# A change to a kernel

A Trainium2 kernel in Tile. Each change is traced through the code before it is run; then its result is given, and at the end why.

## The inputs

From the reference program:

~~~python
D_MODEL = 1024
BATCH = 1
SEQ = 512
DEPTH = 1
MEM_LEN = 256
HEAD_DIM = 64
N_MIXERS = 4
MIX_W = 256
Q_BLOCK = 128
NSA_HEADS = 4
NSA_KV_HEADS = 2
NSA_GROUP = NSA_HEADS // NSA_KV_HEADS
CMP_LEN = 32
CMP_STRIDE = 16
CMP_HID = 256
SEL_BLOCK = 64
SEL_TOPK = 8
WINDOW = 512
FORCE_SCORE = 1e4
SB_HEADS = 4
RNN_W = 256
RNN_BLOCKS = 4
RNN_BW = RNN_W // RNN_BLOCKS
CONV_W = 4
LRU_C = 8.0
MLA_HEADS = 4
MLA_Q_RANK = 192
MLA_KV_RANK = 128
MLA_NOPE = 64
MLA_ROPE = 32
MLA_V = 64
ROPE_THETA = 10000.0
X_HEADS = 4
X_HEAD_DIM = 128
N_GROUPS = 4
EXPERTS_PER_GROUP = 8
N_EXPERTS = N_GROUPS * EXPERTS_PER_GROUP
TOPK_IN_GROUP = 2
D_EXPERT = 512
EXPERT_CHUNK = 256
DN_ALPHA = (2.0 * DEPTH) ** 0.25
DN_BETA = (8.0 * DEPTH) ** -0.25
LN_EPS = 1e-5
RMS_EPS = 1e-6
IN_OFFSETS = tuple(int(o) for o in np.concatenate([[0], np.cumsum(IN_SPLITS)[:-1]]))
N_IN = sum(IN_SPLITS)
kernel_name = 'hybrid_nsa_sb_rglru_mla_hmoe_deepnorm'
~~~

The reference program's inputs, by name, type and shape:

~~~text
x: float32 [1, 512, 1024]
mem: float32 [1, 256, 1024]
w_in: float32 [1, 1024, 6764]
nsa_cmp_pos: float32 [1, 2, 32, 64]
nsa_cmp_w1: float32 [1, 2, 2048, 256]
nsa_cmp_w2: float32 [1, 2, 256, 64]
rnn_conv_w: float32 [1, 4, 256]
rnn_conv_b: float32 [1, 256]
rnn_ga_w: float32 [1, 4, 64, 64]
rnn_ga_b: float32 [1, 256]
rnn_gx_w: float32 [1, 4, 64, 64]
rnn_gx_b: float32 [1, 256]
rnn_lambda: float32 [1, 256]
mla_q_norm: float32 [1, 192]
mla_kv_norm: float32 [1, 128]
mla_w_uq: float32 [1, 192, 384]
mla_w_ukv: float32 [1, 128, 512]
w_branch: float32 [1, 4, 256, 1024]
w_out: float32 [1, 1024, 1024]
ln1_g: float32 [1, 1024]
ln1_b: float32 [1, 1024]
x_wq: float32 [1, 1024, 512]
x_wkv: float32 [1, 1024, 1024]
x_wo: float32 [1, 512, 1024]
ln2_g: float32 [1, 1024]
ln2_b: float32 [1, 1024]
moe_rg_w: float32 [1, 1024, 4]
moe_rg_b: float32 [1, 4]
moe_re_w: float32 [1, 1024, 32]
moe_re_b: float32 [1, 32]
moe_w_gu: float32 [1, 32, 1024, 1024]
moe_w_down: float32 [1, 32, 512, 1024]
ln3_g: float32 [1, 1024]
ln3_b: float32 [1, 1024]
~~~

## The kernel

This version passes the check below. Parts that the changes do not touch are left out, as marked.

~~~python
from contextlib import ExitStack
import numpy as np
import concourse.bass as bass
import concourse.bacc as bacc
import concourse.tile as tile
from concourse import mybir
from concourse.bass_utils import run_bass_kernel_spmd
F32 = mybir.dt.float32
F32R = mybir.dt.float32r
BF16 = mybir.dt.bfloat16
I32 = mybir.dt.int32
U32 = mybir.dt.uint32
AF = mybir.ActivationFunctionType
ALU = mybir.AluOpType
AX = mybir.AxisListType
PSUM = bass.MemoryType.PSUM
S = 512
D = 1024
NT = 4
NK = 8
E = 32
ALPHA = 2.0 ** 0.25
NEG = -1.0e30
SLOT = 64
SHARED = ((0, 0), (0, 1))
RW = 40
RING = 9, 2, 8, 10, 2
EARLY = 3
IN_BUFS = 23
S_BUFS = 8
SW = 520
BR_BUFS = 4
_W = (256, 128, 128, 128, 128, 128, 128, 12, 256, 256, 256, 256, 256, 192, 128, 32, 4096)
_O = np.concatenate([[0], np.cumsum(_W)[:-1]]).astype(int)
(O_AQ, O_AKC, O_AVC, O_AKS, O_AVS, O_AKW, O_AVW, O_AG, O_BQ, O_BK, O_BV, O_CX, O_CG, O_DCQ, O_DCKV,
 O_DKR, O_MG) = [int(o) for o in _O]
N_IN = int(sum(_W))
T_KC, T_VC, T_Q0, T_Q1, T_KS, T_KW, T_MIX, T_BQ0, T_BQ1, T_BK0, T_BK1, T_CKV, T_CQ, T_X0, T_X1, T_G0, T_G1 = range(17)
def _r(a, n):
    return np.arange(a, a + n)
_TILES = [
    _r(O_AKC, 128), _r(O_AVC, 128), _r(O_AQ, 128), _r(O_AQ + 128, 128), _r(O_AKS, 128), _r(O_AKW, 128),
    np.concatenate([_r(O_DCQ + 128, 64), _r(O_DKR, 32), _r(O_AG, 12), np.full(20, N_IN)]),
    _r(O_BQ, 128), _r(O_BQ + 128, 128), _r(O_BK, 128), _r(O_BK + 128, 128),
    _r(O_DCKV, 128), _r(O_DCQ, 128),
    _r(O_CX, 128), _r(O_CX + 128, 128), _r(O_CG, 128), _r(O_CG + 128, 128),
]
_C_IDENT = 0
_C_ALIBI = 128
_C_CAUSAL = _C_ALIBI + 512
_C_SB1 = _C_CAUSAL + 512
_C_SB0 = _C_SB1 + 128
_C_END = _C_SB0 + 128
_C_CMP = _C_END
_C_ROPE = _C_CMP + 512
_C_PERM = _C_ROPE + 512
_C_ALL = _C_PERM + 128
_M_IOTA = 0
_M_IDX = 0
_M_GRP = 256
_M_END = _M_GRP + 32
_M_TRI = _M_END
_M_ALL = _M_TRI + 128
_P_CONVW = 0
_P_CONVB = 8
_P_GAB = 10
_P_GXB = 12
_P_LAM = 14
_P_QN = 16
_P_KVN = 18
_P_POS = 19
_P_W2 = 51
_P_END = _P_W2 + 256
# ... lines 74 to 105 left out
def _ktiles(w, n):
    k, c = w.shape
    return np.ascontiguousarray(w.reshape(k // 128, 128, c // n, n).transpose(2, 1, 0, 3))
def _prep(inp):
# ... lines 110 to 151 left out
    w = np.zeros((128, 2, 2, 128), f)
    for o, n in enumerate(("rnn_ga_w", "rnn_gx_w")):
        for i in range(4):
            t, s = divmod(i, 2)
# ... lines 156 to 169 left out
def f32(ap):
    return ap.bitcast(F32)
class K:
    def __init__(self, tc, a, dbg=None):
        self.tc, self.nc, self.a, self.dbg = tc, tc.nc, a, dbg or {}
        self.n = 0
    def t(self, pool, shape, dt=F32, tag=None, bufs=None):
        self.n += 1
        kw = {} if bufs is None else {"bufs": bufs}
        return pool.tile(shape, dt, tag=tag, name=f"{tag}_{self.n}", **kw)
    def pool(self, st, name, bufs=1, **kw):
        return st.enter_context(self.tc.tile_pool(name=name, bufs=bufs, **kw))
    def dump(self, name, ap):
        if name in self.dbg:
            self.nc.sync.dma_start(self.dbg[name], ap)
    def raw(self, src, wp=None):
        t = self.t(wp or self.wp, [128, 1024], F32, "raw", 3)
        self.nc.sync.dma_start(t, src)
        return t
    def split(self, h, l, src):
        self.nc.scalar.activation(h, src, AF.Copy)
        self.nc.vector.tensor_tensor(l, src, f32(h), op=ALU.subtract)
    def wsplit(self, src, pool=False, r=None, wp=None):
        r = self.raw(src, wp) if r is None else r
        h = self.t(wp or self.wp, [128, 1024], F32R, "wh", 2 if wp is None else 3)
        l = self.t(wp or self.wp, [128, 1024], F32R, "wl", 2 if wp is None else 3)
        self.nc.scalar.activation(h, r, AF.Copy)
        (self.nc.gpsimd if pool else self.nc.vector).tensor_tensor(l, r, f32(h), op=ALU.subtract)
        return h, l
    def recip(self, t):
        for i in range(0, t.shape[1], 128):
            self.nc.vector.reciprocal(t[:, i:i + 128], t[:, i:i + 128])
    def mm(self, out, lhsT, rhs, start, stop):
        self.nc.tensor.matmul(out, lhsT, rhs, start=start, stop=stop, skip_group_check=True)
    def mm3(self, out, pairs, start=True, stop=True):
        n = len(pairs)
        for s in range(3):
            for i, (lh, ll, rh, rl) in enumerate(pairs):
                self.mm(out, ll if s == 2 else lh, rl if s == 1 else rh, start and s == 0 and i == 0,
                        stop and s == 2 and i == n - 1)
    def build(self):
        with ExitStack() as st:
            self.base = self.pool(st, "base")
            self.ident = self.t(self.base, [128, 128], F32, "ident")
            self.wp = self.pool(st, "wp")
            self.front()
            self.right = self.pool(st, "right", side="right")
            self.engines = {e.engine for e in (self.nc.tensor, self.nc.vector, self.nc.scalar)}
            with ExitStack() as order:
                self.mid(st, order)
                self.moe(st, order)
    def front(self):
        nc, a = self.nc, self.a
# ... lines 223 to 271 left out
    def cc(self, o, n):
        return self.cst[:, o - 128:o - 128 + n]
    def pp(self, o, n=1):
        return self.prm[:, o:o + n]
    def first_loads(self):
# ... lines 277 to 280 left out
        def weight(i, half):
            r, h, l = [z[:, 512 * half:512 * half + 512] for z in w[i]]
            nc.sync.dma_start(r, a["winf"][(T_KC, T_VC)[i]][:, 512 * half:512 * half + 512])
            nc.scalar.activation(h, r, AF.Copy)
            (nc.gpsimd if i else nc.vector).tensor_tensor(l, r, f32(h), op=ALU.subtract)
        def column(k):
            r = self.t(self.ip, [128, 512], F32, "in", IN_BUFS)
            nc.sync.dma_start(r, a["xT"][k])
            self.split(self.XH[:, k, :], self.XL[:, k, :], r)
# ... lines 290 to 296 left out
        weight(1, 1)
        for k in range(4, NK):
            column(k)
        return w, self.raw(a["winf"][T_Q0])
    def first_proj(self, w):
        ps = [self.t(self.ps, [128, 512], F32, "mm", 3) for _ in range(2)]
        for i in range(2):
            for k in range(NK):
                _, h, l = [z[:, 128 * k:128 * k + 128] for z in w[i]]
                for s, (x, y) in enumerate(((h, self.XH), (h, self.XL), (l, self.XH))):
                    self.mm(ps[i], x, y[:, k, :], k == 0 and s == 0, k == NK - 1 and s == 2)
        return ps
    def proj(self, t, r=None):
        h, l = self.wsplit(self.a["winf"][t], r=r)
        ps = self.t(self.ps, [128, 512], F32, "mm", 3)
        self.mm3(ps, [(h[:, 128 * k:128 * k + 128], l[:, 128 * k:128 * k + 128], self.XH[:, k, :], self.XL[:, k, :])
                      for k in range(NK)])
        return ps
    def copy_out(self, ps, tag=None, bufs=None):
        t = self.t(self.ip, [128, 512], F32, tag, bufs) if tag else self.t(self.fp, [128, SW], F32, "S", S_BUFS)[:, :512]
        self.nc.scalar.activation(t, ps, AF.Copy)
        return t
    def stack_q(self, ps, scales=(1.0, 1.0)):
        nc = self.nc
        out = []
        for i in range(2):
            own, oth = slice(64 * i, 64 * i + 64), slice(64 - 64 * i, 128 - 64 * i)
            s = self.t(self.ip, [128, 512], F32R, "in", IN_BUFS)
            nc.scalar.activation(s[own], ps[own], AF.Copy, scale=scales[i])
            nc.vector.scalar_tensor_tensor(s[oth], ps[own], scales[i], f32(s[own]), op0=ALU.mult, op1=ALU.subtract)
            out.append(s)
        return out
    def stack_k(self, ps):
        nc = self.nc
        out = []
        for i in range(2):
            own, oth = slice(64 * i, 64 * i + 64), slice(64 - 64 * i, 128 - 64 * i)
            kh = self.t(self.ip, [128, 512], F32R, "in", IN_BUFS)
            kl = self.t(self.ip, [128, 512], F32R, "in", IN_BUFS)
            nc.scalar.activation(kh[own], ps[own], AF.Copy)
            nc.vector.tensor_tensor(kl[own], ps[own], f32(kh[own]), op=ALU.subtract)
            nc.scalar.activation(kh[oth], f32(kh[own]), AF.Copy)
            nc.vector.tensor_copy(kl[oth], f32(kl[own]))
            out.append((kh, kl))
        return out
    def nsa_gates(self):
        nc = self.nc
        p = self.t(self.ps, [128, 512], F32, "t", 2)
        for q in range(NT):
            nc.tensor.transpose(p[:, 128 * q:128 * q + 128], self.tmix[:, 128 * q:128 * q + 128], self.ident)
        g = self.t(self.cp, [128, 4, 12], F32, "g12")
        nc.scalar.activation(g, p.rearrange("p (q c) -> p q c", c=128)[:, :, 96:108], AF.Tanh, scale=0.5)
        nc.vector.tensor_scalar(g, g, 0.5, 0.5, op0=ALU.mult, op1=ALU.add)
        self.g12 = g
    def values(self):
        acc = [self.t(self.ps, [128, 512], F32, "mm", 3) for _ in range(3)] + [self.t(self.ps, [128, 512], F32, "o", 1)]
        for c in range(4):
            h, l = self.wsplit(self.a["wv"][c])
            for q in range(NT):
                self.mm3(acc[q], [(self.XH[:, 2 * c + i, 128 * q:128 * q + 128], self.XL[:, 2 * c + i, 128 * q:128 * q + 128],
                                   h[:, 512 * i:512 * i + 512], l[:, 512 * i:512 * i + 512]) for i in range(2)],
                         start=c == 0, stop=c == 3)
        self.v = []
        for q in range(NT):
            t = self.t(self.ip, [128, 512], F32, "in", IN_BUFS)
            self.nc.scalar.activation(t, acc[q], AF.Copy)
            self.v.append(t)
    def gelu2(self, x, n):
        nc = self.nc
        s = self.stile()[:, :n]
        nc.scalar.activation(s, x, AF.Square)
        nc.vector.tensor_scalar(s, s, 0.044715, 1.0, op0=ALU.mult, op1=ALU.add)
        nc.vector.tensor_tensor(s, s, x, op=ALU.mult)
        nc.scalar.activation(s, s, AF.Tanh, scale=float(np.sqrt(2.0 / np.pi)))
        nc.vector.scalar_tensor_tensor(s, s, 1.0, x, op0=ALU.add, op1=ALU.mult)
        return s
    def stile(self):
        return self.t(self.fp, [128, SW], F32, "S", S_BUFS)
# ... lines 375 to 417 left out
        pt = self.t(self.ps, [128, 512], F32, "t", 2)
        for k in range(2):
            nc.tensor.transpose(pt[:, 128 * k:128 * k + 128], hid[:, 128 * k:128 * k + 128], self.ident)
        hT = self.stile()[:, :256].rearrange("p (k c) -> p k c", c=128)
# ... lines 422 to 463 left out
        pt = self.t(self.ps, [128, 512], F32, "t", 2)
# ... lines 465 to 486 left out
    def softmax(self, score, bias, scale, gate=None):
        nc, fp = self.nc, self.fp
        sm = self.t(fp, [128, 2, 4], F32, "sm", 4)
        tiles = []
# ... lines 491 to 507 left out
    def score64(self, qs, kh, kl):
        def f(q):
            n = max(256, 128 * (q + 1))
            ps = self.t(self.ps, [128, 512], F32, "s", 2)
            for i, k in enumerate((kh, kl)):
                self.mm(ps[:, :n], qs[:, 128 * q:128 * q + 128], k[:, :n], i == 0, i == 1)
            return ps
        return f
    def pv(self, o, half, pts, vcol, start, stop):
        for kt, p in pts:
            self.mm(o[64 * half:64 * half + 64, 128 * kt:512], self.v[kt][:, vcol:vcol + 64], p,
                    start and kt == 0, stop and kt == NT - 1)
    def branch(self, o):
        h = self.t(self.fp, [128, 512], F32R, "brh", BR_BUFS)
        l = self.t(self.fp, [128, 512], F32R, "brl", BR_BUFS)
        self.split(h, l, o)
        return h, l
# ... lines 525 to 538 left out
    def sb_proj(self):
        qs = self.stack_q(self.proj(T_BQ0)) + self.stack_q(self.proj(T_BQ1))
        ks = self.stack_k(self.proj(T_BK0)) + self.stack_k(self.proj(T_BK1))
        return qs, ks
# ... lines 543 to 573 left out
        nc, fp, ip, ps = self.nc, self.fp, self.ip, self.ps
# ... lines 575 to 660 left out
                def score(q, qh=qh, ql=ql, kh=khs[h], kl=kls[h]):
                    n = max(256, 128 * (q + 1))
                    sp = self.t(ps, [128, 512], F32, "s", 2)
                    tk = slice(128 * q, 128 * q + 128)
                    self.mm3(sp[:, :n], [(qh[0:96, tk], ql[0:96, tk], kh[0:96, :n], kl[0:96, :n])])
                    return sp
# ... lines 667 to 776 left out
    def mixed(self, mix):
        nc = self.nc
        self.XH = self.t(self.base, [128, 8, 512], F32R, "XH")
        self.XL = self.t(self.base, [128, 8, 512], F32R, "XL")
        for d in range(8):
            nc.scalar.activation(self.XH[:, d, :], mix[d], AF.Copy, scale=0.5)
            nc.vector.scalar_tensor_tensor(self.XL[:, d, :], mix[d], 0.5, f32(self.XH[:, d, :]), op0=ALU.mult, op1=ALU.subtract)
    def load_ln(self, pool, name, tag=None, bufs=None, queue=None):
        src = self.a[name]
        out = []
        for i in range(2):
            t = self.t(pool, [128, 1024], F32, tag[i] if tag else f"ln{i}", bufs)
            (queue or self.nc.gpsimd).dma_start(t, bass.AP(tensor=src.tensor, offset=src.offset + 1024 * i, ap=[[0, 128], [1, 1024]]))
            out.append(t)
        return out
    def residual(self, stat, q, ch, p, scale):
        z = self.xt[q][:, 512 * ch:512 * ch + 512]
        self.nc.vector.scalar_tensor_tensor(z, z, scale, p, op0=ALU.mult, op1=ALU.add, accum_out=stat[:, ch:ch + 1])
    def norm_whole(self, z, stat, scr):
        nc = self.nc
        c = lambda i: stat[:, i:i + 1]
        nc.vector.tensor_scalar(c(2), c(0), c(1), -1.0 / D, op0=ALU.add, op1=ALU.mult)
        nc.scalar.activation(scr, z, AF.Square, bias=c(2), accum_out=c(3))
        nc.vector.tensor_scalar(c(4), c(3), 1.0 / D, 1e-5, op0=ALU.mult, op1=ALU.add)
        nc.gpsimd.tensor_tensor(c(5), c(4), self.mhalf, op=ALU.pow)
    def norm_square(self, stat, q, ch, scr):
        c = lambda i: stat[:, i:i + 1]
        if ch == 0:
            self.nc.vector.tensor_scalar(c(8), c(0), -2.0 / D ** 1.5, None, op0=ALU.mult)
        cs = slice(512 * ch, 512 * ch + 512)
        self.nc.scalar.activation(scr, self.xt[q][:, cs], AF.Square, scale=D ** -0.5, bias=c(8), accum_out=c(3 + ch))
    def norm_stats(self, stat):
        nc = self.nc
        c = lambda i: stat[:, i:i + 1]
        nc.vector.tensor_tensor(c(9), c(1), c(0), op=ALU.subtract)
        nc.vector.tensor_scalar(c(2), c(0), c(1), -1.0 / D, op0=ALU.add, op1=ALU.mult)
        nc.vector.tensor_scalar(c(7), c(9), -1.0 / D ** 2, None, op0=ALU.mult)
        nc.vector.tensor_scalar(c(7), c(9), c(7), 1e-5, op0=ALU.mult, op1=ALU.add)
    def norm_rstd(self, stat):
        nc = self.nc
        c = lambda i: stat[:, i:i + 1]
        nc.vector.scalar_tensor_tensor(c(3), c(3), c(7), c(4), op0=ALU.add, op1=ALU.add)
        nc.gpsimd.tensor_tensor(c(5), c(3), self.mhalf, op=ALU.pow)
        nc.gpsimd.tensor_tensor(c(6), c(2), c(5), op=ALU.mult)
    def norm_apply(self, z, stat, gb):
        nc = self.nc
        c = lambda i: stat[:, i:i + 1]
        for h in range(2):
            cs = slice(512 * h, 512 * h + 512)
            nc.vector.scalar_tensor_tensor(z[:, cs], z[:, cs], c(2), gb[0][:, cs], op0=ALU.add, op1=ALU.mult)
            nc.vector.scalar_tensor_tensor(z[:, cs], z[:, cs], c(5), gb[1][:, cs], op0=ALU.mult, op1=ALU.add)
    def gains(self, ps, ch):
        out = []
        for i in range(2):
            p = self.t(ps, [128, 512], F32, "acc", 4)
            for k in range(4):
                r = NK * i + 4 * ch + k
                self.mm(p[:, 128 * k:128 * k + 128], self.gbt[:, r:r + 1].to_broadcast([128, 128]), self.ident, True, True)
            out.append(p)
        return out
    def rejoin(self):
        self.xt = [self.t(self.right, [128, 1024], F32, f"xt{q}", 1) for q in range(NT)]
        for cs in (slice(0, 512), slice(512, 1024)):
            for q in range(NT):
                self.nc.gpsimd.tensor_tensor(self.xt[q][:, cs], f32(self.XH[q][:, cs]), f32(self.XL[q][:, cs]), op=ALU.add)
    def regain(self, ch, gb):
        for q in range(NT):
            z = self.xt[q][:, 512 * ch:512 * ch + 512]
            self.nc.vector.tensor_tensor(z, z, gb[0], op=ALU.mult)
            self.nc.vector.tensor_tensor(z, z, gb[1], op=ALU.add)
    def mid(self, outer, order):
        nc, a = self.nc, self.a
        self.xt = []
# ... lines 850 to 857 left out
        self.m0 = self.right
        self.ops = self.pool(outer, "ops", space=PSUM)
        with ExitStack() as st:
# ... lines 861 to 870 left out
            XH, XL = self.XH, self.XL
# ... lines 872 to 910 left out
            TH = self.t(self.base, [128, 8, 512], F32R, "XH")
            TL = self.t(self.base, [128, 8, 512], F32R, "XL")
# ... lines 913 to 940 left out
            def run(g):
                for _ in g:
                    pass
# ... lines 944 to 998 left out
            def attend(f):
                po = self.t(ps, [128, 512], F32, "acc", 4)
                for m in range(2):
                    self.mm(po, vm[:, m, 128 * f:128 * f + 128], probs[f][m], m == 0, m == 1)
                self.split(oh[:, f, :], ol[:, f, :], po)
            acc, wide = {}, []
            def widen(k, pool):
                if k < 2:
                    h = self.t(self.wp, [128, 1024], F32R, "wh", 2)
                    l = self.t(self.wp, [128, 1024], F32R, "wl", 2)
                else:
                    h, l = base[:, 2 * k - 4, :], base[:, 2 * k - 3, :]
                nc.scalar.activation(h, raw[k], AF.Copy)
                (nc.gpsimd if pool else nc.vector).tensor_tensor(l, raw[k], f32(h), op=ALU.subtract)
                wide.append((h, l))
            def out(q, ch, ks, tag="acc"):
                tk, cs = slice(128 * q, 128 * q + 128), slice(512 * ch, 512 * ch + 512)
                if (q, ch) not in acc:
                    acc[q, ch] = self.t(ps, [128, 512], F32, tag, 4 if tag == "acc" else 2)
                for k in ks:
                    h, l = wide[k]
                    for s in range(3):
                        self.mm(acc[q, ch], (ol if s == 2 else oh)[:, k, tk], (l if s == 1 else h)[:, cs],
                                k == 0 and s == 0, k == 3 and s == 2)
            run(project(0))
            ws.append(self.wsplit(a["wq"][2]))
            run(project(1))
            ws.append(self.wsplit(a["wq"][3]))
            score(0)
            run(project(2))
# ... lines 1029 to 1033 left out
            g = project(3)
            next(g)
            attend(0)
            run(g)
# ... lines 1038 to 1062 left out
            def rest(q, ch):
                self.residual(stat[q], q, ch, acc[q, ch], ALPHA)
                square(q, ch)
            def square(q, ch):
                self.norm_square(stat[q], q, ch, self.t(mq, [128, 1024], BF16, "sq")[:, :512])
                if ch == 1:
                    self.norm_stats(stat[q])
            def turn_z(q, ch):
                if ch == 0:
                    zT[q] = self.t(mq, [128, 8, 128], F32, "zT", 2)
                p = self.t(ps, [128, 512], F32, "t", 2)
                for k in range(4):
                    kk = 4 * ch + k
                    nc.tensor.transpose(p[:, 128 * k:128 * k + 128], self.xt[q][:, 128 * kk:128 * kk + 128], self.ident)
                nc.scalar.activation(zT[q][:, 4 * ch:4 * ch + 4, :], p.rearrange("p (k c) -> p k c", c=128), AF.Copy)
            def logits(q, ks=range(NK)):
                if q not in pls:
                    pls[q] = pls[q - 1][:, 256:512] if q % 2 else self.t(ps, [128, 512], F32, "s", 2)
                for k in ks:
                    self.mm(pls[q][:, :RW], zT[q][:, k, :], rw[:, k, :], k == 0, k == NK - 1)
            def spread(q):
                z = self.xt[q]
                nc.scalar.activation(z, z, AF.Identity, scale=stat[q][:, 5:6], bias=stat[q][:, 6:7])
                nc.scalar.activation(self.XH[q], z, AF.Copy)
                for ch in range(2):
                    cs = slice(512 * ch, 512 * ch + 512)
                    nc.gpsimd.tensor_tensor(self.XL[q][:, cs], z[:, cs], f32(self.XH[q][:, cs]), op=ALU.subtract)
            def pick(q):
                return self.route(mq, q, pls[q][:, :RW], rb, stat[q])
            def choose(*g, n=99):
                while g and n:
                    g = [r for r in g if next(r, self) is None]
                    n -= 1
            hot = {}
            def mark(q):
                yield from self.place(mq, q, pls[q][:, 128:128 + E])
                hot[q] = yield from self.onehot_steps(q, self.sid[q], 256)
# ... lines 1100 to 1104 left out
            def layer(k):
                for t in late:
                    out(*t, [k])
# ... lines 1108 to 1129 left out
            one = mark(1)
            next(one)
            layer(2)
            two = pick(2)
# ... lines 1134 to 1136 left out
            rest(3, 0)
            self.residual(stat[3], 3, 1, acc[3, 1], ALPHA)
            self.blocks = [self.t(ps, [128, 2, 256], F32, "acc", 4) for _ in range(4)]
            self.collect(hot[0], 0, range(2))
            turn_z(3, 0)
            turn_z(3, 1)
            square(3, 1)
            choose(two, one)
            fin(3)
            logits(3, range(4))
            logits(3, range(4, 8))
            two = mark(2)
            next(two)
            self.collect(hot[1], 1, range(2))
            self.collect(hot[0], 0, range(2, 4))
# ... lines 1152 to 1155 left out
            three = mark(3)
            next(three)
            self.collect(hot[2], 2, range(2, 4))
            choose(three)
# ... lines 1160 to 1179 left out
    def router_weights(self, bw, mp, ps, rw, rb, gbt):
        nc = self.nc
        bw = bw[:, :8 * RW].rearrange("p (k c) -> p k c", c=RW)
        sw = self.t(mp, [128, 2, RW], F32, "sw")
        nc.vector.tensor_tensor(bw, rw, gbt[:, 8:16].unsqueeze(2).to_broadcast([128, 8, RW]), op=ALU.mult)
        nc.vector.tensor_tensor(rw, rw, gbt[:, 0:8].unsqueeze(2).to_broadcast([128, 8, RW]), op=ALU.mult)
        for i, w in enumerate((rw, bw)):
            nc.vector.tensor_reduce(sw[:, i], w.rearrange("p k c -> p c k"), axis=AX.X, op=ALU.add)
        p = self.t(ps, [128, 512], F32, "s", 2)
        self.mm(p[:, :2 * RW], self.ones, sw.rearrange("p a c -> p (a c)"), True, True)
        nc.vector.tensor_copy(rb[:, 0], p[:, 0:RW])
        nc.vector.tensor_tensor(rb[:, 1], rb[:, 1], p[:, RW:2 * RW], op=ALU.add)
# ... lines 1192 to 1244 left out
    def route_weights(self, mp, ps):
# ... lines 1246 to 1252 left out
        nc.vector.tensor_copy(self.cnt, sc[:, 0, 0:1])
        nc.vector.tensor_tensor(gl, gl, mx[:, :, 0, 0:1].to_broadcast([128, 4, 4]), op=ALU.subtract)
        nc.scalar.activation(gl, gl, AF.Exp)
        nc.vector.tensor_tensor(c(0), mx[:, :, 1, 1:2], mx[:, :, 1, 0:1], op=ALU.subtract)
        nc.scalar.activation(c(0), c(0), AF.Exp)
        nc.vector.tensor_reduce(sc[:, 1], gl, axis=AX.X, op=ALU.add)
# ... lines 1259 to 1261 left out
    def onehot_steps(self, q, rel, n):
        nc = self.nc
        oh = self.t(self.m0, [128, 256], F32R, f"oh{q}", 1)[:, :n]
        io = self.mc[:, _M_IOTA:_M_IOTA + n]
        t = self.t(self.m0, [128, 256], F32, "wt", 3)[:, :n]
        nc.vector.tensor_scalar(t, io, rel[:, 0:1], None, op0=ALU.is_equal)
        yield
        nc.vector.scalar_tensor_tensor(oh, io, rel[:, 1:2], t, op0=ALU.is_equal, op1=ALU.add)
        return oh
    def onehots(self, rel, n):
        steps = [self.onehot_steps(q, rel[q], n) for q in range(NT)]
        out = []
        for i in range(0, NT, 2):
            for g in steps[i:i + 2]:
                next(g)
            out += [self.last(g) for g in steps[i:i + 2]]
        return out
    def last(self, g):
        try:
            while True:
                next(g)
        except StopIteration as e:
            return e.value
    def weigh(self, rel, n):
        nc = self.nc
        io = self.mc[:, _M_IOTA:_M_IOTA + n]
        wo = [self.t(self.m0, [128, 256], F32, f"oh{q}", 1)[:, :n] for q in range(NT)]
        for q in range(NT):
            t = [self.t(self.m0, [128, 256], F32, "wt", 3)[:, :n] for _ in range(2)]
            for j in range(2):
                nc.vector.tensor_scalar(t[j], io, rel[q][:, j:j + 1], self.w[:, q, j:j + 1], op0=ALU.is_equal, op1=ALU.mult)
            nc.vector.tensor_tensor(wo[q], t[0], t[1], op=ALU.add)
        return wo
    def collect(self, oh, q, bs, blocks=None):
        for b in bs:
            p = (blocks or self.blocks)[b]
            for i in range(2):
                d = 2 * b + i
                for j, xs in enumerate((self.XH, self.XL)):
                    self.mm(p[:, i, :oh.shape[1]], xs[q][:, 128 * d:128 * d + 128], oh, q == 0 and i == 0 and j == 0, q == NT - 1 and j == 1)
    def deliver(self, p, b, dst):
        for k, t in enumerate(dst):
            w = t.shape[2]
            for d in (2 * b, 2 * b + 1):
                self.nc.scalar.activation(t[:, d, :], p[:, d - 2 * b, w * k:w * k + w], AF.Identity,
                                          scale=self.gbt[:, d:d + 1], bias=self.gbt[:, NK + d:NK + d + 1])
    def gather(self, ps, oh, dst, work=iter(())):
        for b in range(4):
            p = self.t(ps, [128, 2, 256], F32, "acc", 4)
            for q in range(NT):
                self.collect(oh[q], q, [b], {b: p})
            self.deliver(p, b, dst)
            next(work, None)
            next(work, None)
    def slots(self, mp, ps, wo, cols):
        nc = self.nc
        n = cols.stop - cols.start
        pt = self.t(ps, [128, 512], F32, "s", 2)
        for q in range(NT):
            nc.tensor.transpose(pt[:n, 128 * q:128 * q + 128], wo[q][:, cols], self.ident)
        ohT = self.t(mp, [128, 512], F32R, "ohT", 2)
        ws = self.t(mp, [128, 1], F32, "ws", 3)
        nc.scalar.activation(ohT[:n], pt[:n], AF.Copy, accum_out=ws[:n])
        nc.vector.tensor_scalar(ohT[:n], pt[:n], 0.0, None, op0=ALU.not_equal)
        return ohT, ws
    def combine(self, ps, rows, ohT, yh, yl, scale=1.0):
        for i in range(2 * NT):
            ch, q = divmod(i, NT)
            cs = slice(512 * ch, 512 * ch + 512)
            p = self.t(ps, [128, 512], F32, "s", 2)
            self.mm(p, ohT[:rows, 128 * q:128 * q + 128], yh[:rows, cs], True, False)
            self.mm(p, ohT[:rows, 128 * q:128 * q + 128], yl[:rows, cs], False, True)
            z = self.xt[q][:, cs]
            self.nc.vector.scalar_tensor_tensor(z, z, scale, p, op0=ALU.mult, op1=ALU.add)
            yield
    def halves(self, mp):
        t = self.t(mp, [128, 1024], F32, "hh", 1)
        return t[:, :512], t[:, 512:]
    def chunk(self, src):
        i = self.ci % self.ring_size
        self.ci += 1
        for ring, n in zip(self.rings, RING):
            if i < n:
                break
            i -= n
        t = f32(ring[i]) if isinstance(ring, list) else self.t(ring, [128, 1024], F32, "ring", n)
        self.nc.sync.dma_start(t, src)
        return t
    def load_first(self):
        a = self.a
        self.src = []
        for p in range(E // 2):
            self.src += [a["gu"][2 * p + i, k] for k in range(NK) for i in range(2)]
            self.src += [a["dn"][2 * p + i, k] for k in range(4) for i in range(2)]
        self.got, self.eaten, self.queue = {}, set(), []
        n = len(self.src)
        order = [*range(n - 32), *range(n - 24, n - 24 + 2 * EARLY), *range(n - 32, n - 24), *range(n - 24 + 2 * EARLY, n)]
        self.in_ring = [j for j in order if j not in self.once]
        first = self.in_ring[:self.ring_size]
        for j in first + [22, 23, 18, 19, 20, 21, 15]:
            if j in self.once:
                pool, tag = self.once[j]
                self.got[j] = self.t(pool, [128, 1024], F32, tag, 1)
                self.nc.sync.dma_start(self.got[j], self.src[j])
            else:
                self.got[j] = self.chunk(self.src[j])
    def eat(self, *js):
        self.eaten.update(js)
        while self.ci < len(self.in_ring) and self.in_ring[self.ci - self.ring_size] in self.eaten:
            j = self.in_ring[self.ci]
            self.got[j] = self.chunk(self.src[j])
    def hidden(self, pg, xg, p, k):
        js = [24 * p + 2 * k + i for i in range(2)]
        for ch in range(2):
            for i in (1, 0):
                self.mm(pg[ch][64 * i:64 * i + 64], xg[:, k, 64 * i:64 * i + 64],
                        self.got[js[i]][:, 512 * ch:512 * ch + 512], k == 0, k == NK - 1)
        self.eat(*js)
    def activate(self, mp, pg):
        h, hT = self.halves(mp)
        with self.tc.high_priority():
            self.nc.scalar.activation(h, pg[0], AF.Silu)
            self.nc.vector.tensor_tensor(h, h, pg[1], op=ALU.mult)
        return h, hT
    def turn(self, ps, h, hT):
        pt = self.t(ps, [128, 512], F32, "t", 2)
        with self.tc.high_priority():
            for k in range(4):
                self.nc.tensor.transpose(pt[:, 128 * k:128 * k + 128], h[:, 128 * k:128 * k + 128], self.ident)
            self.nc.scalar.activation(hT, pt, AF.Copy)
    def down(self, ps, hT, p):
        py = [self.t(ps, [128, 512], F32, "t", 2) for _ in range(2)]
        quarters = [y[:, 256 * i:256 * i + 256] for y in py for i in range(2)]
        for c in range(4):
            self.down_quarter(quarters, hT, p, c, (1, 0))
        return py
    def down_quarter(self, py, hT, p, c, experts):
        js = [24 * p + 16 + 2 * c + i for i in range(2)]
        for k in range(4):
            for i in experts:
                self.mm(py[c][64 * i:64 * i + 64], hT[:, 128 * k + 64 * i:128 * k + 64 * i + 64],
                        self.got[js[i]][:, 256 * k:256 * k + 256], k == 0, k == 3)
        self.eat(*[js[i] for i in experts])
    def scaled(self, py, ws):
        nc = self.nc
        yh = self.t(self.m2, [128, 1024], F32R, "yh", 1)
        yl = self.t(self.m2, [128, 1024], F32R, "yl", 1)
        for ch in range(2):
            cs = slice(512 * ch, 512 * ch + 512)
            nc.scalar.activation(yh[:, cs], py[ch], AF.Copy, scale=ws)
            nc.vector.scalar_tensor_tensor(yl[:, cs], py[ch], ws, f32(yh[:, cs]), op0=ALU.mult, op1=ALU.subtract)
        return yh, yl
    def finish(self, mp, ps, hT, p, ohT, ws):
        nc = self.nc
        py = [self.t(ps, [128, 512], F32, tag, 2)[:, :256] for tag in "ttss"]
        yh = self.t(self.m2, [128, 1024], F32R, "yh", 1)
        yl = self.t(self.m2, [128, 1024], F32R, "yl", 1)
        stat = self.t(mp, [128, 16, NT], F32, "stat")
        v = lambda i: stat[:, i]
        c = lambda i, q: stat[:, i, q:q + 1]
        acc = {}
        def scale(b):
            cs, y = slice(256 * b, 256 * b + 256), py[b]
            if b < 3:
                nc.scalar.activation(yh[:, cs], y, AF.Copy, scale=ws)
            else:
                nc.vector.tensor_scalar(yh[:, cs], y, ws, None, op0=ALU.mult)
            nc.vector.scalar_tensor_tensor(yl[:, cs], y, ws, f32(yh[:, cs]), op0=ALU.mult, op1=ALU.subtract)
        def spill(b):
            cs = slice(256 * b, 256 * b + 256)
            for q in range(NT):
                if q % 2 == 0:
                    t = self.t(ps, [128, 512], F32, "acc", 4)
                o = acc[b, q] = t[:, 256 * (q % 2):256 * (q % 2) + 256]
                for i, y in enumerate((yh, yl)):
                    self.mm(o, ohT[:, 128 * q:128 * q + 128], y[:, cs], i == 0, i == 1)
        def add(b):
            for q in range(NT):
                z = self.xt[q][:, 256 * b:256 * b + 256]
                nc.vector.scalar_tensor_tensor(z, z, 1.0, acc[b, q], op0=ALU.mult, op1=ALU.add, accum_out=c(b, q))
        def square(b):
            for q in range(NT):
                nc.scalar.activation(self.t(mp, [128, 2048], BF16, "hh", 1)[:, :256], self.xt[q][:, 256 * b:256 * b + 256], AF.Square,
                                     scale=D ** -0.5, bias=c(4, q), accum_out=c(5 + b, q))
        def tt(o, x, y, op):
            nc.vector.tensor_tensor(v(o), v(x), v(y), op=op)
        def down(b, *experts):
            self.down_quarter(py, hT, p, b, experts)
        down(0, 0, 1)
        scale(0)
        down(1, 0)
        spill(0)
        down(1, 1)
        scale(1)
        add(0)
        nc.vector.tensor_scalar(v(4), v(0), -4.0 / D ** 1.5, None, op0=ALU.mult)
        down(2, 0)
        spill(1)
        down(2, 1)
        scale(2)
        square(0)
        add(1)
        square(1)
        tt(9, 0, 1, ALU.add)
        down(3, 0)
        down(3, 1)
        scale(3)
        spill(2)
        add(2)
        square(2)
        tt(9, 9, 2, ALU.add)
        nc.vector.scalar_tensor_tensor(v(5), v(5), 1e-5, v(6), op0=ALU.add, op1=ALU.add)
        spill(3)
        gb = self.load_ln(mp, "ln3", ("xg", "xg"), 2, nc.sync)
        add(3)
        square(3)
        tt(9, 9, 3, ALU.add)
        nc.vector.tensor_scalar(v(9), v(9), -1.0 / D, None, op0=ALU.mult)
        tt(5, 5, 7, ALU.add)
        halves = [(q, h) for q in range(NT) for h in range(2) if (h, q) not in SHARED]
        def part(q, h):
            cs = slice(512 * h, 512 * h + 512)
            return self.xt[q][:, cs], gb[0][:, cs], gb[1][:, cs], self.a["out"][128 * q:128 * q + 128, cs]
        def centre(q, h):
            z, g, _, _ = part(q, h)
            nc.vector.scalar_tensor_tensor(z, z, c(9, q), g, op0=ALU.add, op1=ALU.mult)
        centre(*halves[0])
        nc.vector.scalar_tensor_tensor(v(10), v(4), -D ** 0.5, v(9), op0=ALU.mult, op1=ALU.add)
        centre(*halves[1])
        nc.vector.scalar_tensor_tensor(v(10), v(10), -1.0, v(10), op0=ALU.mult, op1=ALU.mult)
        tt(5, 5, 8, ALU.add)
        tt(5, 5, 10, ALU.add)
        nc.gpsimd.tensor_tensor(v(11), v(5), self.mhalf.to_broadcast([128, NT]), op=ALU.pow)
        nc.gpsimd.tensor_tensor(v(12), v(9), v(11), op=ALU.mult)
        for t in halves[2:]:
            centre(*t)
        for h, q in SHARED:
            z, g, b, o = part(q, h)
            nc.scalar.activation(z, z, AF.Identity, scale=c(11, q), bias=c(12, q))
            nc.gpsimd.tensor_tensor(z, z, g, op=ALU.mult)
            nc.gpsimd.tensor_tensor(z, z, b, op=ALU.add)
            nc.scalar.dma_start(o, z)
        for t in halves:
            z, _, b, o = part(*t)
            nc.vector.scalar_tensor_tensor(z, z, c(11, t[0]), b, op0=ALU.mult, op1=ALU.add)
            nc.sync.dma_start(o, z)
    def overflow(self, m1, mp, ps):
        nc, tc, a = self.nc, self.tc, self.a
        most = nc.values_load(self.cnt[0:1, 0:1], min_val=0, max_val=S)
        with tc.If(most > SLOT):
            off = self.t(mp, [128, 1], F32, "off")
            eid = self.t(mp, [128, 1], F32, "eid")
            nc.vector.memset(off, 0.0)
            with tc.For_i(SLOT, most, SLOT):
                nc.vector.tensor_scalar(off, off, float(SLOT), None, op0=ALU.add)
                nc.vector.memset(eid, 0.0)
                with tc.For_i(0, E, 1) as e:
                    self.overflow_expert(m1, mp, ps, off, eid, a["gu"][bass.ds(e, 1)], a["dn"][bass.ds(e, 1)])
                    nc.vector.tensor_scalar(eid, eid, 1.0, None, op0=ALU.add)
    def overflow_expert(self, m1, mp, ps, off, eid, gu, dn):
        nc = self.nc
        rel = [self.t(mp, [128, 2], F32, f"rel{q}", 2) for q in range(NT)]
        for q in range(NT):
            nc.vector.tensor_scalar(rel[q], self.eidx[q], eid, -1.0e6, op0=ALU.is_equal, op1=ALU.mult)
            nc.vector.scalar_tensor_tensor(rel[q], self.rk[q], off, rel[q], op0=ALU.subtract, op1=ALU.add)
            nc.vector.tensor_scalar(rel[q], rel[q], 1.0e6, None, op0=ALU.add)
        oh = self.onehots(rel, SLOT)
        xg = self.t(mp, [128, 8, 128], F32, "xg", 2)[:, :, :SLOT]
        self.gather(ps, oh, [xg])
        wo = self.weigh(rel, SLOT)
        ohT, ws = self.slots(m1, ps, wo, slice(0, SLOT))
        def stream(src, n, width, parts):
            for c in range(n):
                w = self.t(self.m2, [128, 1024], F32, ("yh", "yl")[c % 2], 1)
                nc.gpsimd.dma_start(w, src[0, c])
                for i in range(1024 // width):
                    out, lhs, start, stop = parts(c, i)
                    self.mm(out[:SLOT], lhs, w[:, width * i:width * i + width], start, stop)
        pg = [self.t(ps, [128, 512], F32, "acc", 4) for _ in range(2)]
        stream(gu, NK, 512, lambda c, i: (pg[i], xg[:, c, :], c == 0, c == NK - 1))
        h, hT = self.halves(mp)
        nc.scalar.activation(h[:SLOT], pg[0][:SLOT], AF.Silu)
        nc.vector.tensor_tensor(h[:SLOT], h[:SLOT], pg[1][:SLOT], op=ALU.mult)
        pt = self.t(ps, [128, 512], F32, "s", 2)
        for k in range(4):
            nc.tensor.transpose(pt[:, SLOT * k:SLOT * k + SLOT], h[:SLOT, 128 * k:128 * k + 128], self.ident[:SLOT, :SLOT])
        nc.scalar.activation(hT[:, :4 * SLOT], pt[:, :4 * SLOT], AF.Copy)
        py = [self.t(ps, [128, 512], F32, "t", 2) for _ in range(2)]
        stream(dn, 4, 256, lambda c, k: (py[c // 2][:, 256 * (c % 2):256 * (c % 2) + 256], hT[:, SLOT * k:SLOT * k + SLOT], k == 0, k == 3))
        yh = self.t(self.m2, [128, 1024], F32R, "yh", 1)
        yl = self.t(self.m2, [128, 1024], F32R, "yl", 1)
        for ch in range(2):
            cs = slice(512 * ch, 512 * ch + 512)
            nc.scalar.activation(yh[:SLOT, cs], py[ch][:SLOT], AF.Copy, scale=ws[:SLOT])
            nc.vector.scalar_tensor_tensor(yl[:SLOT, cs], py[ch][:SLOT], ws[:SLOT], f32(yh[:SLOT, cs]), op0=ALU.mult, op1=ALU.subtract)
        for _ in self.combine(ps, SLOT, ohT, yh, yl):
            pass
    def moe(self, st, order):
        nc, ps = self.nc, self.ops
        self.ci = 0
        pool = lambda name: self.pool(st, name, reuse_waits="tile")
        rings = [pool("ringC"), pool("ringD")]
        self.m2 = pool("moe2")
        mp = m1 = pool("moe1")
        self.rings = [self.ringA, self.ringB, self.wide] + [[self.t(r, [128, 1024], F32, f"ring{i}") for i in range(n)] for r, n in zip(rings, RING[3:])]
        self.ring_size = sum(RING)
        self.once = {15: (mp, "hh"), 22: (self.m2, "yh"), 23: (self.m2, "yl")}
        self.once.update({18 + q: (self.right, f"xt{q}") for q in range(NT)})
        n = E // 2
        def prep(qd):
            if qd:
                nc.vector.tensor_scalar(self.sids, self.sids, -256.0, None, op0=ALU.add)
            return self.onehots(self.sid, 256)
        def fetch(oh, work):
            xg = [self.t(mp, [128, 8, 128], F32, "xg", 2) for _ in range(2)]
            self.gather(ps, oh, xg, work)
            return xg
        def slots(b):
            return self.slots(m1, ps, wo, slice(128 * b, 128 * b + 128))
        loads = ExitStack()
        loads.enter_context(self.tc.manual_schedule(engines={nc.sync.engine}))
        self.load_first()
        xgs = [self.t(mp, [128, 8, 128], F32, "xg", 2) for _ in range(2)]
        for b in range(4):
            self.deliver(self.blocks[b], b, xgs)
        done = None
        for p in range(n):
            work = iter(()) if done is None else self.combine(ps, 128, *done, scale=ALPHA if p == 1 else 1.0)
            if p == n // 2 - 1:
                ohT, ws = slots(p % 2)
                for _ in work:
                    pass
                self.overflow(m1, mp, ps)
            if p < n - 1:
                pg = [self.t(ps, [128, 512], F32, "acc" if p else "t", 4 if p else 2) for _ in range(2)]
            for k in range(EARLY if p == n - 1 else 0, NK):
                self.hidden(pg, xgs[p % 2], p, k)
                if 0 < p < n - 1 and k == 3 and p != n // 2 - 1:
                    ohT, ws = slots(p % 2)
                if p % 2 and p + 1 < n and k == 3:
                    oh = prep((p + 1) // 2)
                if k >= 2 and p > 1:
                    next(work, None)
                if p == n - 1:
                    next(work, None)
                    next(work, None)
            h, hT = self.activate(mp, pg)
            if p < 2:
                gb = self.gains(ps, p)
            else:
                next(work, None)
            self.turn(ps, h, hT)
            if p == 1:
                self.regain(1, gb)
                next(work)
                next(work)
                py = self.down(ps, hT, p)
            if p == 0:
                self.route_weights(m1, ps)
                wo = self.weigh(self.sid, 256)
            if p % 2 and p + 1 < n:
                xgs = fetch(oh, work)
            for _ in work:
                pass
            if p % 2 and p + 1 < n:
                wo = self.weigh(self.sid, 256)
            if p == n - 1:
                self.finish(mp, ps, hT, p, ohT, ws)
                break
            if p == n - 2:
                pg = [self.t(ps, [128, 512], F32, "acc", 4) for _ in range(2)]
                for k in range(EARLY):
                    self.hidden(pg, xgs[1], p + 1, k)
                nxt = slots(1)
            if p != 1:
                py = self.down(ps, hT, p)
            if p == 0:
                ohT, ws = slots(0)
            done = (ohT, *self.scaled(py, ws))
            if p == n - 2:
                ohT, ws = nxt
            if p == 0:
                self.rejoin()
                self.regain(0, gb)
        loads.close()
        order.close()
_IN = ("cst", "mcst", "x", "xT", "winf", "wv", "wing", "wbr", "wout", "wq", "wk", "wxv", "memT", "wxo", "ln1", "ln2", "ln3",
       "rw", "rb", "gbt", "gu", "dn", "w1", "prm", "wsm")
def kernel(**inputs):
    arrays = _prep(inputs)
    nc = bacc.Bacc("TRN2", target_bir_lowering=False, num_devices=1)
    a = {n: nc.dram_tensor(n, arrays[n].shape, F32, kind="ExternalInput").ap() for n in _IN}
    a["out"] = nc.dram_tensor("out", (S, D), F32, kind="ExternalOutput").ap()
    with tile.TileContext(nc, schedule_with_timeline_sim=True) as tc:
        K(tc, a).build()
    r = run_bass_kernel_spmd(nc, [arrays], core_ids=[0])
    return r.results[0]["out"].reshape(1, S, D)
~~~

## The check

Each version is built for the chip and then run in the instruction-level simulator with its race detector on. The run must end, and the outputs must be finite and agree with the reference within bounds. A version can fail by a data race, a semaphore race, a deadlock, NaN or inf, wrong values, a read of memory that it has not written, or a refusal by the build. The simulator fills memory that was never written with NaN and refuses most reads of bytes that still belong to an earlier tile. Tile gives a tile its slot at its first write; tiles of one tag take their slots in the order in which the code first writes them, while other ready work may be reordered; a deadlock over slots is found when the kernel is built.

## Change 1, to the kernel above

~~~diff
--- before.py
+++ after.py
@@ -25,7 +25,6 @@
 SHARED = ((0, 0), (0, 1))
 RW = 40
 RING = 9, 2, 8, 10, 2
-EARLY = 3
 IN_BUFS = 23
 S_BUFS = 8
 SW = 520
@@ -1355,7 +1354,9 @@
             self.src += [a["dn"][2 * p + i, k] for k in range(4) for i in range(2)]
         self.got, self.eaten, self.queue = {}, set(), []
         n = len(self.src)
-        order = [*range(n - 32), *range(n - 24, n - 24 + 2 * EARLY), *range(n - 32, n - 24), *range(n - 24 + 2 * EARLY, n)]
+        order = [*range(n - 32), *range(n - 24, n - 8)]
+        for c in range(4):
+            order += [i + 2 * c + e for i in (n - 32, n - 8) for e in range(2)]
         self.in_ring = [j for j in order if j not in self.once]
         first = self.in_ring[:self.ring_size]
         for j in first + [22, 23, 18, 19, 20, 21, 15]:
@@ -1377,8 +1378,11 @@
                 self.mm(pg[ch][64 * i:64 * i + 64], xg[:, k, 64 * i:64 * i + 64],
                         self.got[js[i]][:, 512 * ch:512 * ch + 512], k == 0, k == NK - 1)
         self.eat(*js)
-    def activate(self, mp, pg):
-        h, hT = self.halves(mp)
+    def activate(self, mp, pg, h=None):
+        if h is None:
+            h, hT = self.halves(mp)
+        else:
+            hT = [self.t(self.m0, [128, 256], F32, f"oh{i}", 1) for i in range(2)]
         with self.tc.high_priority():
             self.nc.scalar.activation(h, pg[0], AF.Silu)
             self.nc.vector.tensor_tensor(h, h, pg[1], op=ALU.mult)
@@ -1388,7 +1392,11 @@
         with self.tc.high_priority():
             for k in range(4):
                 self.nc.tensor.transpose(pt[:, 128 * k:128 * k + 128], h[:, 128 * k:128 * k + 128], self.ident)
-            self.nc.scalar.activation(hT, pt, AF.Copy)
+            if isinstance(hT, list):
+                for i, t in enumerate(hT):
+                    self.nc.scalar.activation(t, pt[:, 256 * i:256 * i + 256], AF.Copy)
+            else:
+                self.nc.scalar.activation(hT, pt, AF.Copy)
     def down(self, ps, hT, p):
         py = [self.t(ps, [128, 512], F32, "t", 2) for _ in range(2)]
         quarters = [y[:, 256 * i:256 * i + 256] for y in py for i in range(2)]
@@ -1399,7 +1407,8 @@
         js = [24 * p + 16 + 2 * c + i for i in range(2)]
         for k in range(4):
             for i in experts:
-                self.mm(py[c][64 * i:64 * i + 64], hT[:, 128 * k + 64 * i:128 * k + 64 * i + 64],
+                t = hT[k // 2][:, 128 * (k % 2):] if isinstance(hT, list) else hT[:, 128 * k:]
+                self.mm(py[c][64 * i:64 * i + 64], t[:, 64 * i:64 * i + 64],
                         self.got[js[i]][:, 256 * k:256 * k + 256], k == 0, k == 3)
         self.eat(*[js[i] for i in experts])
     def scaled(self, py, ws):
@@ -1411,67 +1420,56 @@
             nc.scalar.activation(yh[:, cs], py[ch], AF.Copy, scale=ws)
             nc.vector.scalar_tensor_tensor(yl[:, cs], py[ch], ws, f32(yh[:, cs]), op0=ALU.mult, op1=ALU.subtract)
         return yh, yl
-    def finish(self, mp, ps, hT, p, ohT, ws):
-        nc = self.nc
-        py = [self.t(ps, [128, 512], F32, tag, 2)[:, :256] for tag in "ttss"]
-        yh = self.t(self.m2, [128, 1024], F32R, "yh", 1)
-        yl = self.t(self.m2, [128, 1024], F32R, "yl", 1)
+    def finish(self, mp, ps, last):
+        nc = self.nc
+        y = [self.t(self.m2, [128, 2, 2, 256], F32R, tag, 1) for tag in ("yh", "yl")]
         stat = self.t(mp, [128, 16, NT], F32, "stat")
         v = lambda i: stat[:, i]
         c = lambda i, q: stat[:, i, q:q + 1]
-        acc = {}
-        def scale(b):
-            cs, y = slice(256 * b, 256 * b + 256), py[b]
-            if b < 3:
-                nc.scalar.activation(yh[:, cs], y, AF.Copy, scale=ws)
-            else:
-                nc.vector.tensor_scalar(yh[:, cs], y, ws, None, op0=ALU.mult)
-            nc.vector.scalar_tensor_tensor(yl[:, cs], y, ws, f32(yh[:, cs]), op0=ALU.mult, op1=ALU.subtract)
-        def spill(b):
-            cs = slice(256 * b, 256 * b + 256)
+        py, acc = {}, {}
+        def down(b, j, *experts):
+            if (b, j) not in py:
+                py[b, j] = self.t(ps, [128, 512], F32, "ts"[j], 2)[:, :256]
+            self.down_quarter({b: py[b, j]}, last[j][1], last[j][0], b, experts)
+        def scale(b, j):
+            ws, o = last[j][3], y[b % 2][:, j]
+            nc.scalar.activation(o[:, 0], py[b, j], AF.Copy, scale=ws)
+            nc.vector.scalar_tensor_tensor(o[:, 1], py[b, j], ws, f32(o[:, 0]), op0=ALU.mult, op1=ALU.subtract)
+        def spill(b, j):
             for q in range(NT):
-                if q % 2 == 0:
+                if j == 0 and q % 2 == 0:
                     t = self.t(ps, [128, 512], F32, "acc", 4)
-                o = acc[b, q] = t[:, 256 * (q % 2):256 * (q % 2) + 256]
-                for i, y in enumerate((yh, yl)):
-                    self.mm(o, ohT[:, 128 * q:128 * q + 128], y[:, cs], i == 0, i == 1)
+                    acc[b, q], acc[b, q + 1] = t[:, :256], t[:, 256:]
+                for i in range(2):
+                    self.mm(acc[b, q], last[j][2][:, 128 * q:128 * q + 128], y[b % 2][:, j, i], j == 0 and i == 0 and q % 2 == 0, j == 1 and i == 1)
         def add(b):
             for q in range(NT):
                 z = self.xt[q][:, 256 * b:256 * b + 256]
                 nc.vector.scalar_tensor_tensor(z, z, 1.0, acc[b, q], op0=ALU.mult, op1=ALU.add, accum_out=c(b, q))
         def square(b):
             for q in range(NT):
-                nc.scalar.activation(self.t(mp, [128, 2048], BF16, "hh", 1)[:, :256], self.xt[q][:, 256 * b:256 * b + 256], AF.Square,
+                nc.scalar.activation(self.t(self.m0, [128, 256], F32, "wt", 3), self.xt[q][:, 256 * b:256 * b + 256], AF.Square,
                                      scale=D ** -0.5, bias=c(4, q), accum_out=c(5 + b, q))
         def tt(o, x, y, op):
             nc.vector.tensor_tensor(v(o), v(x), v(y), op=op)
-        def down(b, *experts):
-            self.down_quarter(py, hT, p, b, experts)
-        down(0, 0, 1)
-        scale(0)
-        down(1, 0)
-        spill(0)
-        down(1, 1)
-        scale(1)
-        add(0)
-        nc.vector.tensor_scalar(v(4), v(0), -4.0 / D ** 1.5, None, op0=ALU.mult)
-        down(2, 0)
-        spill(1)
-        down(2, 1)
-        scale(2)
-        square(0)
-        add(1)
-        square(1)
-        tt(9, 0, 1, ALU.add)
-        down(3, 0)
-        down(3, 1)
-        scale(3)
-        spill(2)
-        add(2)
-        square(2)
-        tt(9, 9, 2, ALU.add)
-        nc.vector.scalar_tensor_tensor(v(5), v(5), 1e-5, v(6), op0=ALU.add, op1=ALU.add)
-        spill(3)
+        for b in range(4):
+            down(b, 0, 0, 1)
+            scale(b, 0)
+            if b:
+                spill(b - 1, 1)
+                add(b - 1)
+                if b == 1:
+                    nc.vector.tensor_scalar(v(4), v(0), -4.0 / D ** 1.5, None, op0=ALU.mult)
+                else:
+                    tt(9, 0 if b == 2 else 9, b - 1, ALU.add)
+                square(b - 1)
+                if b == 3:
+                    nc.vector.scalar_tensor_tensor(v(5), v(5), 1e-5, v(6), op0=ALU.add, op1=ALU.add)
+            down(b, 1, 0)
+            spill(b, 0)
+            down(b, 1, 1)
+            scale(b, 1)
+        spill(3, 1)
         gb = self.load_ln(mp, "ln3", ("xg", "xg"), 2, nc.sync)
         add(3)
         square(3)
@@ -1592,20 +1590,16 @@
                 for _ in work:
                     pass
                 self.overflow(m1, mp, ps)
-            if p < n - 1:
-                pg = [self.t(ps, [128, 512], F32, "acc" if p else "t", 4 if p else 2) for _ in range(2)]
-            for k in range(EARLY if p == n - 1 else 0, NK):
+            pg = [self.t(ps, [128, 512], F32, "acc" if p else "t", 4 if p else 2) for _ in range(2)]
+            for k in range(NK):
                 self.hidden(pg, xgs[p % 2], p, k)
-                if 0 < p < n - 1 and k == 3 and p != n // 2 - 1:
+                if p and k == 3 and p != n // 2 - 1:
                     ohT, ws = slots(p % 2)
                 if p % 2 and p + 1 < n and k == 3:
                     oh = prep((p + 1) // 2)
                 if k >= 2 and p > 1:
                     next(work, None)
-                if p == n - 1:
-                    next(work, None)
-                    next(work, None)
-            h, hT = self.activate(mp, pg)
+            h, hT = self.activate(mp, pg, h if p == n - 1 else None)
             if p < 2:
                 gb = self.gains(ps, p)
             else:
@@ -1625,21 +1619,17 @@
                 pass
             if p % 2 and p + 1 < n:
                 wo = self.weigh(self.sid, 256)
+            if p == n - 2:
+                last, done = [(p, hT, ohT, ws)], None
+                continue
             if p == n - 1:
-                self.finish(mp, ps, hT, p, ohT, ws)
+                self.finish(mp, ps, [*last, (p, hT, ohT, ws)])
                 break
-            if p == n - 2:
-                pg = [self.t(ps, [128, 512], F32, "acc", 4) for _ in range(2)]
-                for k in range(EARLY):
-                    self.hidden(pg, xgs[1], p + 1, k)
-                nxt = slots(1)
             if p != 1:
                 py = self.down(ps, hT, p)
             if p == 0:
                 ohT, ws = slots(0)
             done = (ohT, *self.scaled(py, ws))
-            if p == n - 2:
-                ohT, ws = nxt
             if p == 0:
                 self.rejoin()
                 self.regain(0, gb)
~~~

### Trace

1. Hunks in order.
 - `EARLY` removed; `order` rebuilt in `load_first`.
 - `activate` takes an optional `h`; `hT` can then be a list of two [128, 256] tiles, tags `oh0`, `oh1` in `self.m0`.
 - `turn` writes that list in two copies; `down_quarter` picks the tile by `k // 2`.
 - `finish` handles two expert pairs: `y` tiles [128, 2, 2, 256] under `yh`/`yl`, `py` on PSUM tags `t`/`s`, shared `acc` sums, squares into tag `wt`, one loop over `b`.
 - Main loop: `pg` made for every p, `slots` at k == 3 also for p = 15, p = 14 stores `last` and continues, p = 15 calls the new `finish`.

2. Load order. `n` = 16·24 = 384. `order` is 0..351, then 360..375, then per c: 352+2c, 353+2c, 376+2c, 377+2c. That is 352 + 16 + 16 = 384 entries, each once. Pair 14 has gate/up at 336..351 and down at 352..359; pair 15 has 360..375 and 376..383. Consumption is hidden(14), hidden(15), then per b `down(b, 0, 0, 1)`, `down(b, 1, 0)`, `down(b, 1, 1)`, which is the same sequence.

3. Can the ring stall? `ring_size` is 31, and 7 chunks sit in `once`, leaving 377 ring positions. Position P loads when position P-31 is eaten. Chunk 352 is order index 368, position 361, and waits on position 330, chunk 337, eaten at p = 14, k = 0. The final position 376 waits on position 345, chunk 360, eaten at p = 15, k = 0. Every load is therefore written before `finish`, none waits on a later consumer, and `got[js[i]]` always exists.

4. `h` for p = 15. It is the loop variable from p = 14, the first half of tile `hh`; the second half is `hT` of pair 14. Does the new Silu write destroy something live? `turn` for p = 14 transposed `h` earlier in code, so the write has a tracked WAR on those transposes. `hT` occupies columns 512..1023 and is not touched by writes to 0..511. The single `hh` slot stays held to the end; would another request wait for ever? The old `square` asked for `hh`, but the new one asks for `wt`, and `activate` skips `halves` when `h` is given. No second `hh` request remains.

5. Tags `oh0`, `oh1`. Their previous tiles are `wo[0]`, `wo[1]` from `weigh` at p = 13. Readers are `slots(0)` at p = 14, k = 3 and `slots(1)` at p = 15, k = 3. The new tiles are first written in `turn` at p = 15, after both in code, so the release precedes the write, whatever the raised priority does. No `prep` or `weigh` follows, since both need `p + 1 < n`. Each tile is [128, 256] F32, the tag's existing size. Copy i takes `pt` columns 256i..256i+255, namely transposes k = 2i and 2i+1; `down_quarter` reads `hT[k // 2][:, 128 * (k % 2):]`, then `64 * i`. For k = 3, i = 1 that is tile 1, columns 192..255, originally 448..511. Correct.

6. Other retained handles. `ohT` has 2 slots: pair 13 is read by the combine drained at p = 14; pair 14's slot coexists with it, and pair 15 takes pair 13's. `ws` has 3 slots. `last` entries are `(p, hT, ohT, ws)`; indices 0, 1, 2, 3 are used as such. At p = 15 `work` is empty because `done` is None, while pair 13's combine was exhausted by `for _ in work`.

7. PSUM tags are acc 4, t 2, s 2, eight banks. `py[b, 0]` uses t and `py[b, 1]` uses s, four allocations each over two slots; the b = 2 pair needs only `scale(0, j)`, coded earlier. Turn(15)'s `pt` precedes `py[0, 0]` on t, and `slots(1)` precedes `py[0, 1]` on s. For acc, pg(14) and pg(15) are consumed by activation; `spill(2, 0)` needs the b = 0 tiles, whose `add(0)` ran in iteration 1. No slot cycle.

8. `down(b, 0, 0, 1)` interleaves experts on partitions 0..63 and 64..127 of one bank, each with its own start. The Trainium skill's page on PSUM says that groups in different quadrants of a bank are independent, so neither start clears the other's bits.

9. Accumulation flags in `spill`. Two q share one bank. Start is `j == 0 and i == 0 and q % 2 == 0`. Trip b = 0, j = 0: q = 0, i = 0 clears the whole bank over four quadrants and writes columns 0..255; i = 1 adds. q = 1 has no start: columns 256..511 have clear bits, so i = 0 overwrites and i = 1 adds. With j = 1, all four add. Could an odd-q start wipe the even sum? It has none. The PSUM page gives exactly this idiom: first_mm only on the first matmul in the bank, disjoint columns for the rest. Could q = 1 run ahead of q = 0's start? Both need the same `y` half, `ohT` and bank; the earlier has the earlier place and the tile's first write. Matmuls complete in issue order.

10. `y` layout. `y[b % 2][:, j]` is [128, 2, 256], high at index 0, low at 1; `spill` reads `[:, j, i]`. Overwrite at b = 2: `scale(2, 0)` follows `spill(0, 0)`, and `scale(2, 1)` follows `spill(0, 1)` coded at b = 1. `scale(b, 0)` precedes `spill(b - 1, 1)`, but that one reads the other parity's tile. At 1024 fp32 words the tile equals the old `yh` size. Both matmul operands are F32R. The old `yh`/`yl` occupants are pair 13's, read by the combine that ended at p = 14.

11. Statistics. b = 1: `add(0)`, v4 set, `square(0)` reads v4. b = 2: add(1), v9 = v0 + v1, square(1). b = 3: add(2), v9 += v2, square(2), then v5 = v5 + 1e-5 + v6, with 5 and 6 both written. After the loop: add(3), square(3), v9 += v3, v5 += v7, later v8. Each term enters once. `add` reads `acc` only after `spill(b, 1)` for every q, so a DVE read of a shared bank follows both halves' matmuls in dependency order. The scratch for `square` is F32 [128, 256] with accumulator output, and nothing reads the scratch itself.

12. `gb` on the two `xg` slots waits for hidden(14) and hidden(15) to finish with `xgs`; its DMAs come after all ring loads on the sync queue. Nothing that frees `xg` waits on `gb`.

13. Unseen lines: `EARLY` might be named in an omitted part, but its printed uses in `load_first` and `moe` are all replaced. Space: no new tag or larger tile; `oh*`, `wt`, `yh`, `yl` keep their sizes.

14. Weighing. No fault was found. The riskiest new access is the odd-q accumulation without a start into a bank shared by two groups over two expert pairs; it closes with `j == 0 and i == 0 and q % 2 == 0`, since the even-q first matmul clears the whole bank and the columns are disjoint. Next is the reuse of `oh0`/`oh1`, closed by `slots` at `k == 3` standing before `activate`. The forecast is a pass.

Verdict before the run: it passes the check (chance of passing: 86 in 100).

### Result

The version passed the check.

## Why change 1 passed

A near version deadlocked:

~~~text
DeadlockException: Deadlock detected!
Tile xg_1803_9210 (needed by I-9211, InstDMACopy from kernel.py::788) is waiting for a slot of tag 'xg' of pool 'moe1' (bufs=2); all of that tag's slots are held by xg_1713_8652, xg_1802_9208.
Tile ohT_1759_8946 (needed by I-8948, InstActivation from kernel.py::1323) is waiting for a slot of tag 'ohT' of pool 'moe1' (bufs=2); all of that tag's slots are held by ohT_1686_8565, ohT_1739_8848.
Tile s_1762_8958 (needed by I-8959, InstMatmult from kernel.py::202) is waiting for a slot of tag 's' of pool 'ops' (bufs=2); all of that tag's slots are held by s_1758_8941, s_1761_8950.
[cut]
~~~

From that version to this one:

~~~diff
--- before.py
+++ after.py
@@ -1621,5 +1621,5 @@
                 wo = self.weigh(self.sid, 256)
             if p == n - 2:
-                last = [(p, hT, ohT, ws)]
+                last, done = [(p, hT, ohT, ws)], None
                 continue
             if p == n - 1:
~~~

The change could most easily have broken at the third `ohT`. Tag `ohT` has two slots, and pairs 13, 14 and 15 each make one. Pair 15's tile can be written only if pair 13's has no reader left.

`last, done = [(p, hT, ohT, ws)], None` ensures that. Pair 13's `combine` ends in `for _ in work` at p = 14, and at p = 15 `work` is `iter(())`.

The near version left `done` holding pair 13, so p = 15 built a second `combine` on it. That generator steps at k = 2, before `slots(1)` at k == 3, and again afterwards, still reading pair 13's `ohT`. The message fits: `ohT_1759` waits while `ohT_1686` and `ohT_1739`, likely pairs 13 and 14, hold the slots. `s_1758` is likely the `pt` of `slots`, which cannot be released until `ohT` is written. `s_1761` and `s_1762` are likely the next `combine` tiles. Why `s_1761` stays held is not printed; likely its vector add is behind the blocked `slots` work. The `xg` wait for `gb` follows from the stall.

The deciding rule, from the code and the message, is that a tag's slot frees only after its tile's last access, which for `ohT` here is its last reader. Without the deadlock pair 13 would have been added twice (not run).

The trace in hindsight. Step 6 decided it: it counted the two `ohT` slots, gave pair 13's to pair 15, and closed with "`work` is empty because `done` is None". Step 14 ranked the odd-q accumulation as riskiest, while the near run broke at step 6's place. The recount of 384 order entries, 377 ring positions, waits on chunks 337 and 360, and the PSUM tags agrees with the code. The result settles for the simulator the shared-bank start flags of step 9, the `oh0`/`oh1` reuse of step 5 and the possible unseen use of `EARLY` in step 13; on a chip these are not run.

To carry over. When a change defers a pipelined stage with an early `continue`, check every variable carried into the next trip for a stale generator input, and count the tiles of each tag that it keeps alive against `bufs`.
